# A change to a kernel

A Trainium2 kernel in Tile for eight cores. Each change is traced through the code before it is run; then its result is given, and at the end why.

## The reference

~~~python
import jax, jax.numpy as jnp
from jax import lax
import numpy as np
D_MODEL = 1024
BATCH = 1
SEQ = 1024
DEPTH = 1
CHUNK = 64
N_PREV_CHUNKS = 8
BAND_CHUNKS = N_PREV_CHUNKS + 1
N_HEADS = 16
HEAD_DIM = 64
D_ATTN = N_HEADS * HEAD_DIM
D_CONV = D_MODEL
CONV_WIDTH = 3
MAX_REL = 256
D_FF = 4 * D_MODEL
N_BRANCHES = 2
EPS = 1e-6
NEG_INF = -1e30
kernel_name = "chunk_causal_hybrid_attn_shortconv_block"
def rms_norm(x, g):
    xf = x.astype(jnp.float32)
    y = xf * lax.rsqrt(jnp.mean(xf * xf, axis=-1, keepdims=True) + EPS)
    return (y * g.astype(jnp.float32)).astype(x.dtype)
def chunk_band(t):
    b, nc, c, h, dh = t.shape
    tp = jnp.pad(t, ((0, 0), (N_PREV_CHUNKS, 0), (0, 0), (0, 0), (0, 0)))
    band = jnp.stack([tp[:, o:o + nc] for o in range(BAND_CHUNKS)], axis=2)
    return band.reshape(b, nc, BAND_CHUNKS * c, h, dh)
def chunked_relpos_attention(q, k, v, q_norm_g, k_norm_g, rel_bias):
    b, s, _ = q.shape
    nc = s // CHUNK
    kw = BAND_CHUNKS * CHUNK
    q = rms_norm(q.reshape(b, nc, CHUNK, N_HEADS, HEAD_DIM), q_norm_g)
    k = rms_norm(k.reshape(b, nc, CHUNK, N_HEADS, HEAD_DIM), k_norm_g)
    v = v.reshape(b, nc, CHUNK, N_HEADS, HEAD_DIM)
    kb = chunk_band(k)
    vb = chunk_band(v)
    q_idx = jnp.arange(CHUNK)[:, None]
    k_idx = jnp.arange(kw)[None, :]
    dist = q_idx - k_idx + N_PREV_CHUNKS * CHUNK
    rel_idx = jnp.clip(dist, -MAX_REL, MAX_REL) + MAX_REL
    bias = rel_bias[:, rel_idx].astype(jnp.float32)
    key_chunk = jnp.arange(nc)[:, None] + (jnp.arange(kw) // CHUNK)[None, :] - N_PREV_CHUNKS
    valid = key_chunk >= 0
    scale = HEAD_DIM ** -0.5
    scores = jnp.einsum('bnqhd,bnkhd->bnhqk', q, kb).astype(jnp.float32) * scale
    scores = scores + bias[None, None]
    scores = jnp.where(valid[None, :, None, None, :], scores, NEG_INF)
    probs = jax.nn.softmax(scores, axis=-1).astype(vb.dtype)
    out = jnp.einsum('bnhqk,bnkhd->bnqhd', probs, vb)
    return out.reshape(b, s, D_ATTN)
def gated_short_conv(bg, cg, xc, conv_w, conv_b):
    s = xc.shape[1]
    u = cg * xc
    up = jnp.pad(u, ((0, 0), (CONV_WIDTH - 1, 0), (0, 0)))
    conv = conv_b + sum(conv_w[j] * up[:, j:j + s] for j in range(CONV_WIDTH))
    return bg * conv
def setup_float32(seed: int = 0) -> dict:
    key = jax.random.key(0)
    ks = jax.random.split(key, 20)
    f32 = jnp.float32
    d_in = 3 * D_ATTN + 3 * D_CONV
    return {
        "x": jax.random.normal(ks[0], (BATCH, SEQ, D_MODEL), f32),
        "norm1_g": 1.0 + 0.05 * jax.random.normal(ks[1], (D_MODEL,), f32),
        "w_in": jax.random.normal(ks[2], (D_MODEL, d_in), f32) * D_MODEL ** -0.5,
        "q_norm_g": 1.0 + 0.05 * jax.random.normal(ks[3], (HEAD_DIM,), f32),
        "k_norm_g": 1.0 + 0.05 * jax.random.normal(ks[4], (HEAD_DIM,), f32),
        "rel_bias": 0.5 * jax.random.normal(ks[5], (N_HEADS, 2 * MAX_REL + 1), f32),
        "conv_w": jax.random.normal(ks[6], (CONV_WIDTH, D_CONV), f32) * CONV_WIDTH ** -0.5,
        "conv_b": 0.02 * jax.random.normal(ks[7], (D_CONV,), f32),
        "w_attn_proj": jax.random.normal(ks[8], (D_ATTN, D_MODEL), f32) * D_ATTN ** -0.5,
        "w_conv_proj": jax.random.normal(ks[9], (D_CONV, D_MODEL), f32) * D_CONV ** -0.5,
        "w_gate": jax.random.normal(ks[10], (D_MODEL, N_BRANCHES * D_MODEL), f32) * D_MODEL ** -0.5,
        "b_gate": 0.02 * jax.random.normal(ks[11], (N_BRANCHES * D_MODEL,), f32),
        "w_out": jax.random.normal(ks[12], (D_MODEL, D_MODEL), f32) * D_MODEL ** -0.5,
        "norm2_g": 1.0 + 0.05 * jax.random.normal(ks[13], (D_MODEL,), f32),
        "w_up": jax.random.normal(ks[14], (D_MODEL, D_FF), f32) * D_MODEL ** -0.5,
        "w_down": jax.random.normal(ks[15], (D_FF, D_MODEL), f32) * D_FF ** -0.5,
    }
def reference_float32(x, norm1_g, w_in, q_norm_g, k_norm_g, rel_bias, conv_w, conv_b,
              w_attn_proj, w_conv_proj, w_gate, b_gate, w_out, norm2_g, w_up, w_down):
    for _ in range(DEPTH):
        h = rms_norm(x, norm1_g)
        proj = jnp.einsum('bsd,de->bse', h, w_in)
        q, k, v, bg, cg, xc = jnp.split(
            proj,
            [D_ATTN, 2 * D_ATTN, 3 * D_ATTN,
             3 * D_ATTN + D_CONV, 3 * D_ATTN + 2 * D_CONV],
            axis=-1)
        y_attn = chunked_relpos_attention(q, k, v, q_norm_g, k_norm_g, rel_bias)
        y_conv = gated_short_conv(bg, cg, xc, conv_w, conv_b)
        y_attn = jnp.einsum('bse,ed->bsd', y_attn, w_attn_proj)
        y_conv = jnp.einsum('bse,ed->bsd', y_conv, w_conv_proj)
        gates = jax.nn.sigmoid(jnp.einsum('bsd,de->bse', h, w_gate) + b_gate)
        g_attn, g_conv = jnp.split(gates, 2, axis=-1)
        merged = g_attn * y_attn + g_conv * y_conv
        x = x + jnp.einsum('bsd,de->bse', merged, w_out)
        h2 = rms_norm(x, norm2_g)
        u = jnp.square(jax.nn.relu(jnp.einsum('bsd,df->bsf', h2, w_up)))
        x = x + jnp.einsum('bsf,fd->bsd', u, w_down)
    return x
_drawn_inputs = setup_float32
def setup_float32(seed=0):
    import zlib
    import numpy as np
    out = dict(_drawn_inputs(seed))
    spreads = {}
    factors = {'q_norm_g': 8.0, 'k_norm_g': 8.0, 'conv_b': 5.523, 'b_gate': 8.0}
    for name, (base, spread) in spreads.items():
        noise = np.random.default_rng([zlib.crc32(name.encode()), seed]).standard_normal(out[name].shape)
        drawn = base * np.exp(spread * noise) if base else spread * noise
        out[name] = __import__('jax').numpy.asarray(drawn.astype(out[name].dtype))
    for name, factor in factors.items():
        out[name] = (out[name] * factor).astype(out[name].dtype)
    return out
def setup_inputs():
    return {k: jnp.asarray(v).astype(jnp.bfloat16) for k, v in setup_float32(0).items()}
def reference(**inputs):
    out = reference_float32(**{k: v.astype(jnp.float32) for k, v in inputs.items()})
    return jax.tree.map(lambda v: v.astype(jnp.bfloat16), out)
~~~

## The kernel

This version passes the check below.

~~~python
import concourse.bass as bass
from concourse import mybir
from concourse.masks import make_identity
from concourse.kernels.custom_comms.mesh import (
    tile_mesh_allgather_device,
    tile_mesh_alltoall_device,
)
AF = mybir.ActivationFunctionType
ALU = mybir.AluOpType
BF = mybir.dt.bfloat16
F32 = mybir.dt.float32
GROUPS = [list(range(8))]
EPS = 1e-6
NEG = -1e30
def input_shard_spec():
    every = ("core_a", "core_b", "hbm")
    return {
        "rel_bias": (every, None),
        "conv_w": (None, every),
        "conv_b": (every,),
        "w_gate": (None, every),
        "b_gate": (every,),
    }
def kernel(tc, ins, outs):
    nc = tc.nc
    x, w_in = ins["x"][0], ins["w_in"]
    out = outs[0][0]
    with (
        tc.sbuf_pool(name="const", bufs=1) as cp,
        tc.sbuf_pool(name="work", bufs=2) as wp,
        tc.sbuf_pool(name="weights", bufs=14) as wc,
        tc.psum_pool(name="ps", bufs=2) as ps,
    ):
        def dep(inst, prev, kind, reason):
            tc.add_manual_dep(inst.ins, prev.ins.name,
                              mybir.DependencyInfo(kind, mybir.DependencyReason.DATA), reason=reason)
        bulk = []
        def load(dst, src, behind=None, eng=nc.sync):
            d = eng.dma_start(out=dst, in_=src)
            if behind:
                dep(d, behind, mybir.DependencyClass.Sync, "leave the queue to the exchange")
            depth = 6 if len(bulk) < 18 else 3
            if len(bulk) >= depth:
                dep(d, bulk[-depth], mybir.DependencyClass.Sync, "load pacing")
            bulk.append(d)
        def slot(name):
            return wc.tile([128, 4096], BF, name=name, tag="wch")
        ppid = nc.gpsimd.partition_id()
        xts = []
        xall = wp.tile([128, 8192], BF, name="xall", tag="xall", bufs=1)
        win_t = [slot("wqkv"), slot("wconv")]
        win = [t[:, 0:3072].rearrange("p (k j c) -> p k j c", k=8, j=3) for t in win_t]
        def load_x(i, eng=nc.sync):
            t = xall[:, i * 1024:(i + 1) * 1024]
            load(t, x[i * 128:(i + 1) * 128, :], eng=eng)
            xts.append(t)
        def load_win(j, a, b):
            load(win[j // 3][:, a:b, j % 3, :],
                 w_in[a * 128:b * 128, bass.ds(pid * 128 + j * 1024, 128)].rearrange("(k p) c -> p k c", p=128))
        load_x(0)
        pid = nc.sync.partition_id()
        load_x(1, nc.scalar)
        load_win(0, 0, 4)
        load_win(1, 0, 4)
        load_x(2)
        load_win(0, 4, 8)
        load_win(1, 4, 8)
        load_x(3)
        qkb = cp.tile([128, 2, 64], BF, name="qkb")
        nc.sync.dma_start(out=qkb[:, 0, :], in_=ins["q_norm_g"][:].unsqueeze(0).to_broadcast([128, 64]))
        nc.sync.dma_start(out=qkb[:, 1, :], in_=ins["k_norm_g"][:].unsqueeze(0).to_broadcast([128, 64]))
        load_win(2, 0, 8)
        prm = cp.tile([22, 128], BF, name="prm")
        for i in range(4, 8):
            load_x(i)
        for a, b, src in ((8, 16, ins["norm2_g"][:].rearrange("(k p) -> k p", p=128)),
                          (16, 18, ins["b_gate"][:].rearrange("(k p) -> k p", p=128)),
                          (18, 21, ins["conv_w"][:, :]), (21, 22, ins["conv_b"][:].unsqueeze(0))):
            nc.sync.dma_start(out=prm[a:b, :], in_=src)
        for j in (4, 5, 3):
            load_win(j, 0, 8)
        wg_t = cp.tile([128, 2, 4, 256], BF, name="wg")
        wg = [wg_t[:, a] for a in range(2)]
        load(wg_t[:].rearrange("p a k c -> p (a k) c"), ins["w_gate"][:, :].rearrange("(k p) c -> p k c", p=128))
        x_own = cp.tile([128, 1024], BF, name="x_own")
        def chunk(src, behind=None):
            t = slot("wch")
            p, a, b = src.shape
            v = t[:].rearrange("p (a b) -> p a b", a=a)
            load(v[:, 0:a // 2], src[:, 0:a // 2], behind)
            load(v[:, a // 2:a], src[:, a // 2:a])
            return v
        wz = cp.tile([128, 128], BF, name="wz")
        nc.vector.memset(wz[:], 0.0)
        warm = cp.tile([128, 1], F32, name="warm")
        nc.scalar.activation(warm[:], wz[:, 0:1], AF.Exp)
        nc.scalar.dma_start(out=prm[0:8, :], in_=ins["norm1_g"][:].rearrange("(k p) -> k p", p=128))
        wacc = ps.tile([128, 512], F32, name="wacc", tag="acc")
        for _ in range(36):
            nc.tensor.matmul(wacc[:, 0:128], lhsT=wz[:], rhs=wz[:], start=True, stop=True)
        half = cp.tile([128, 4], F32, name="half")
        nc.vector.memset(half[:], -0.5)
        qn = [cp.tile([128, 2, 128], BF, name=f"qn{b}") for b in range(2)]
        sqs = [cp.tile([128, 4, 65], F32, name=f"sqs{b}") for b in range(2)]
        for b in range(2):
            nc.vector.memset(sqs[b][:, :, 64:65], EPS)
        U = cp.tile([128, 1026], BF, name="U")
        nc.vector.memset(U[:, 0:2], 0.0)
        rbs = cp.tile([2, 512], BF, name="rbs")
        nc.gpsimd.dma_start(out=rbs[:, 0:384], in_=ins["rel_bias"][:, 129:513])
        ident = cp.tile([128, 128], BF, name="ident")
        make_identity(nc, ident[:])
        brev = wp.tile([128, 640], F32, name="brev", tag="t", bufs=3)[:].bitcast(BF)
        brev = brev[:, 0:768].rearrange("p (h j) -> p h j", h=2)
        def load_brev():
            nc.vector.tensor_copy(out=rbs[:, 384:512], in_=rbs[:, 383:384].to_broadcast([2, 128]))
            for h in range(2):
                r = rbs[h:h + 1, :]
                nc.gpsimd.dma_start(out=brev[:, h, :],
                                    in_=bass.AP(r.tensor, r.offset, [list(r.ap[0]), [1, 128], [1, 384]]))
        prmT = cp.tile([128, 22], F32, name="prmT")
        g1, g2, bgt, cw, cb = prmT[:, 0:8], prmT[:, 8:16], prmT[:, 16:18], prmT[:, 18:21], prmT[:, 21:22]
        hbg = cp.tile([128, 2], F32, name="hbg")
        def prm_T(a, b):
            ptp = ps.tile([128, 1024], BF, name="ptp", tag="att")
            nc.tensor.transpose(ptp[:, 0:b], prm[0:b, :], ident[0:b, 0:b])
            nc.vector.tensor_copy(out=prmT[:, a:b], in_=ptp[:, a:b])
            if b > 16:
                nc.vector.tensor_scalar(out=hbg[:], in0=bgt, scalar1=0.5, scalar2=None, op0=ALU.mult)
        snd_c = cp.tile([128, 8, 128], BF, name="snd_c")
        snd_a = cp.tile([128, 8, 128], BF, name="snd_a")
        hT = wp.tile([128, 8, 1024], BF, name="hT", tag="hT", bufs=1)
        dgs, pss = {}, {}
        SPLIT = 2
        def norm1(i):
            ss = wp.tile([128, 3], F32, name="ss", tag="ss", bufs=5)
            junk = snd_a[:].rearrange("p a b -> p (a b)")
            if i < SPLIT:
                n = 544
                nc.vector.tensor_tensor_reduce(out=snd_c[:].rearrange("p a b -> p (a b)")[:, n:1024], in0=xts[i][:, n:1024],
                                               in1=xts[i][:, n:1024], scale=1.0 / 1024, scalar=EPS, op0=ALU.mult, op1=ALU.add,
                                               accum_out=ss[:, 1:2])
                nc.scalar.activation(junk[:, 0:n], xts[i][:, 0:n], AF.Square, scale=1.0 / 32, accum_out=ss[:, 0:1])
                nc.gpsimd.tensor_tensor(out=ss[:, 1:2], in0=ss[:, 1:2], in1=ss[:, 0:1], op=ALU.add)
            else:
                nc.scalar.activation(junk, xts[i], AF.Square, scale=1.0 / 32, accum_out=ss[:, 0:1])
                nc.gpsimd.tensor_scalar(out=ss[:, 1:2], in0=ss[:, 0:1], scalar1=EPS, scalar2=None, op0=ALU.add)
            nc.gpsimd.tensor_tensor(out=ss[:, 2:3], in0=ss[:, 1:2], in1=half[:, 0:1], op=ALU.pow)
            dgs[i] = ss
            if i == 3 or i > 4:
                diag(i, nc.gpsimd)
        def diag(i, eng=nc.vector):
            dg = wp.tile([128, 128], BF, name="dg", tag="dg", bufs=3)
            eng.tensor_scalar(out=dg[:], in0=ident[:], scalar1=dgs[i][:, 2:3], scalar2=None, op0=ALU.mult)
            dgs[i] = dg
        def make_hT_mm(i):
            tp = ps.tile([128, 8, 128], F32, name="htp", tag="sc")
            for k in range(8):
                nc.tensor.matmul(tp[:, k, :], lhsT=xts[i][:, k * 128:(k + 1) * 128], rhs=dgs[i][:], start=True, stop=True)
            pss["h", i] = tp
        def make_hT_out(i):
            tp = pss["h", i]
            n = 4 if i < 5 else 8
            for k in range(0, 8, n):
                nc.vector.tensor_tensor(out=hT[:, k:k + n, i * 128:(i + 1) * 128], in0=tp[:, k:k + n, :],
                                        in1=g1[:, k:k + n].unsqueeze(2).to_broadcast([128, n, 128]), op=ALU.mult)
        QKT = cp.tile([128, 2, 1024], BF, name="QKT")
        V = cp.tile([128, 8, 2, 65], BF, name="V")
        nc.gpsimd.memset(V[:, :, :, 64:65], 1.0)
        gqk = cp.tile([128, 64], F32, name="gqk")
        VA = 3
        def qkv_mm(i):
            if i == VA - 1:
                acc = ps.tile([128, 1024], BF, name="qkv", tag="att")[:].bitcast(F32)
            else:
                acc = ps.tile([128, 512], F32, name="qkv", tag="acc")
            n = 256 if i < VA else 384
            for k in range(8):
                nc.tensor.matmul(acc[:, 0:n], lhsT=hT[:, k, i * 128:(i + 1) * 128],
                                 rhs=win[0][:, k].rearrange("p j c -> p (j c)")[:, 0:n], start=(k == 0), stop=(k == 7))
            pss[i] = acc
        def v_first(ii):
            if ii[0] == 0:
                pss["v"] = ps.tile([128, 1024], F32, name="vacc", tag="sc")
            acc = pss["v"]
            for i in ii:
                for k in range(8):
                    nc.tensor.matmul(acc[:, i * 128:(i + 1) * 128], lhsT=hT[:, k, i * 128:(i + 1) * 128],
                                     rhs=win[0][:, k, 2, :], start=(k == 0), stop=(k == 7))
        def v_out():
            acc = pss["v"]
            nc.scalar.copy(V[:, 0:VA, :, 0:64], acc[:, 0:VA * 128].rearrange("p (i h d) -> p i h d", i=VA, h=2))
        rqs = {}
        def qkv_sq(i):
            acc, sq = pss[i], sqs[i % 2]
            nc.scalar.activation(sq[:, :, 0:64], acc[:, 0:256].rearrange("p (a b) -> p a b", a=4), AF.Square, scale=0.125)
            if i >= VA:
                nc.scalar.copy(V[:, i, :, 0:64], acc[:, 256:384].rearrange("p (h d) -> p h d", h=2))
            rq = wp.tile([128, 4], F32, name="rq", tag="rq", bufs=3)
            rqs[i] = rq
        def qkv_sum(i):
            rq, sq = rqs[i], sqs[i % 2]
            nc.vector.tensor_reduce(out=rq[:], in_=sq[:], axis=mybir.AxisListType.X, op=ALU.add)
            nc.gpsimd.tensor_tensor(out=rq[:], in0=rq[:], in1=half[:], op=ALU.pow)
        def qk_norm(i):
            acc, q, rq = pss[i], qn[i % 2], rqs[i]
            for h in range(2):
                nc.vector.scalar_tensor_tensor(out=q[:, 0, h * 64:(h + 1) * 64], in0=acc[:, h * 64:(h + 1) * 64],
                                               scalar=rq[:, h:h + 1], in1=gqk[:], op0=ALU.mult, op1=ALU.mult)
            nc.vector.tensor_tensor(out=q[:, 1, :].rearrange("p (h d) -> p h d", h=2),
                                    in0=acc[:, 128:256].rearrange("p (h d) -> p h d", h=2),
                                    in1=rq[:, 2:4].unsqueeze(2).to_broadcast([128, 2, 64]), op=ALU.mult)
        def qk_T(i):
            if i < 6:
                tp = ps.tile([128, 1024], BF, name="qkt", tag="att")
            else:
                tp = ps.tile([128, 512], F32, name="qkt", tag="acc")[:].bitcast(BF)
            for j in range(2):
                nc.tensor.transpose(tp[:, j * 128:(j + 1) * 128], qn[i % 2][:, j, :], ident[:])
            nc.scalar.copy(QKT[:, :, i * 128:(i + 1) * 128], tp[:, 0:256].rearrange("p (j t) -> p j t", j=2))
        bias = cp.tile([128, 2, 640], BF, name="bias")
        def make_bias():
            nc.gpsimd.tensor_copy(out=bias[:, :, 256:640], in_=brev[:, :, ::-1])
            nc.gpsimd.tensor_copy(out=bias[:, :, 0:256], in_=brev[:, :, 383:384].to_broadcast([128, 2, 256]))
            nc.gpsimd.memset(bias[0:64, :, 576:640], NEG)
            nc.gpsimd.memset(bias[64:128, :, 0:64], NEG)
        rcv_c = cp.tile([128, 8, 128], BF, name="rcv_c")
        rcv_a = cp.tile([128, 8, 128], BF, name="rcv_a")
        cst = {}
        def proj_T(w, j, th, early, mid=None):
            if early:
                acc = ps.tile([128, 1024], F32, name="cacc", tag="sc")[:, 0:512]
            else:
                acc = ps.tile([128, 512], F32, name="cacc", tag="acc")[:]
            for k in range(8):
                nc.tensor.matmul(acc, lhsT=w[k // 4][:, k % 4, j * 128:(j + 1) * 128], rhs=hT[:, k, th * 512:(th + 1) * 512],
                                 start=(k == 0), stop=(k == 7))
                if k == 3:
                    yield
                    if mid:
                        mid()
                    yield
            yield
            cst["acc"] = acc
        wcn = [win_t[1][:, a * 1536:(a + 1) * 1536].rearrange("p (k c) -> p k c", k=4) for a in range(2)]
        def conv_cg(th, early=False):
            yield from proj_T(wcn, 1, th, early)
            cgs = wp.tile([128, 512], F32, name="cgs", tag="f512", bufs=4)
            nc.scalar.copy(cgs[:], cst["acc"])
            cst["cg"] = cgs
        def conv_xc(th, early=False):
            yield from proj_T(wcn, 2, th, early)
            o = th * 512
            nc.vector.tensor_tensor(out=U[:, 2 + o:2 + o + 512], in0=cst["acc"], in1=cst["cg"][:], op=ALU.mult)
            t1 = wp.tile([128, 512], F32, name="t1", tag="f512", bufs=4)
            nc.gpsimd.tensor_scalar(out=t1[:], in0=U[:, o + 2:o + 514], scalar1=cw[:, 2:3], scalar2=cb,
                                    op0=ALU.mult, op1=ALU.add)
            for w in (1,) if early else (1, 0):
                t2 = wp.tile([128, 512], F32, name="t2", tag="f512", bufs=4)
                nc.gpsimd.tensor_scalar(out=t2[:], in0=U[:, o + w:o + w + 512], scalar1=cw[:, w:w + 1], scalar2=0.0,
                                        op0=ALU.mult, op1=ALU.add)
                nc.gpsimd.tensor_tensor(out=t1[:], in0=t1[:], in1=t2[:], op=ALU.add)
            cst["t1"] = t1
        def conv_bg(th, early=False):
            o = th * 512
            def taps():
                t1 = cst["t1"]
                nc.vector.scalar_tensor_tensor(out=t1[:], in0=U[:, o:o + 512], scalar=cw[:, 0:1], in1=t1[:],
                                               op0=ALU.mult, op1=ALU.add)
            yield from proj_T(wcn, 0, th, early, taps if early else None)
            nc.vector.tensor_tensor(out=snd_c[:, th * 4:th * 4 + 4, :].rearrange("p a b -> p (a b)"),
                                    in0=cst["acc"], in1=cst["t1"][:], op=ALU.mult)
            if th == 1:
                tile_mesh_alltoall_device(tc, rcv_c[:], snd_c[:], "R p S f -> S p R f", replica_groups=GROUPS, stream="c")
        def gate(j, th, early=False):
            yield from proj_T(wg, j, th, early)
            tg = wp.tile([128, 512], F32, name="tg", tag="f512", bufs=4)
            nc.scalar.activation(tg[:], cst["acc"], AF.Tanh, bias=hbg[:, j:j + 1], scale=0.5)
            cst["gate"] = nc.gpsimd.tensor_scalar(out=part(0, 16).rearrange("p (s j) f -> p s (j f)", j=2)[:, th * 4:th * 4 + 4, j * 128:(j + 1) * 128],
                                    in0=tg[:].rearrange("p (a b) -> p a b", a=4), scalar1=0.5, scalar2=0.5,
                                    op0=ALU.mult, op1=ALU.add)
            if j == 1 and th == 1:
                tile_mesh_alltoall_device(tc, part(16, 16).rearrange("p (r j) f -> p r (j f)", r=8),
                                          part(0, 16).rearrange("p (s j) f -> p s (j f)", s=8),
                                          "R p S f -> S p R f", replica_groups=GROUPS, stream="g")
        def drain(g):
            for _ in g:
                pass
        def step(g):
            if g is not None:
                next(g, None)
        def span(qb):
            nk = min(qb + 1, 5)
            return nk, nk * 128
        def score_mm(qb):
            nk, W = span(qb)
            k0 = (qb + 1 - nk) * 128
            scs = []
            for h in range(2):
                if qb < 4 and h == 1:
                    scs.append(scs[0][:, 512:1024])
                else:
                    scs.append(ps.tile([128, 1024], F32, name="sc", tag="sc"))
            for a in range(0, W, 512):
                n = min(512, W - a)
                for h in range(2):
                    r = slice(h * 64, h * 64 + 64)
                    nc.tensor.matmul(scs[h][:, a:a + n], lhsT=QKT[r, 0, qb * 128:(qb + 1) * 128],
                                     rhs=QKT[r, 1, k0 + a:k0 + a + n], start=True, stop=True)
            return dict(qb=qb, sc=scs, t=[], nm=[], P=[])
        def score_max(st, h):
            nk, W = span(st["qb"])
            t = wp.tile([128, 640], F32, name="t", tag="t", bufs=3)
            nm = wp.tile([128, 1], F32, name="nm", tag="nm", bufs=4)
            nc.vector.tensor_tensor_reduce(out=t[:, 0:W], in0=st["sc"][h][:, 0:W], in1=bias[:, h, 640 - W:640],
                                           scale=-1.0, scalar=3e38, op0=ALU.add, op1=ALU.min, accum_out=nm[:])
            st["t"].append(t)
            st["nm"].append(nm)
        def score_exp(st, h):
            nk, W = span(st["qb"])
            P = wp.tile([128, 640], BF, name="P", tag="P", bufs=4)
            nc.scalar.activation(P[:, 0:W], st["t"][h][:, 0:W], AF.Exp, bias=st["nm"][h][:], scale=-1.0)
            st["P"].append(P)
        def out_T(st):
            qb = st["qb"]
            tp = ps.tile([128, 512], F32, name="ot", tag="acc")[:].bitcast(BF)
            nc.tensor.transpose(tp[:, 0:128], st["ob"][:].rearrange("p h d -> p (h d)"), ident[:])
            nc.scalar.copy(snd_a[:, qb, :], tp[:, 0:128])
        def attend(pst, st, nst, fill, whole, hook=None):
            qb = st["qb"]
            nk, W = span(qb)
            if nst:
                score_max(nst, 0)
            if not nst:
                step(fill)
            at, PTs = [], []
            for h in range(2):
                if h == 1 and qb < 2:
                    at.append(at[0][:, W:2 * W])
                else:
                    at.append(ps.tile([128, 1024], BF, name="att", tag="att")[:])
                for j in range(nk):
                    nc.tensor.transpose(at[h][:, j * 128:(j + 1) * 128], st["P"][h][:, j * 128:(j + 1) * 128], ident[:])
                PTs.append(wp.tile([128, 640], BF, name="PT", tag="PT"))
                if h == 0 and pst:
                    out_T(pst)
            nc.vector.tensor_copy(out=PTs[0][:, 0:W], in_=at[0][:, 0:W])
            nc.scalar.copy(PTs[1][:, 0:W], at[1][:, 0:W])
            if nst:
                score_max(nst, 1)
                score_exp(nst, 0)
                score_exp(nst, 1)
            step(fill)
            if whole:
                step(fill)
                step(fill)
            o = at[0][:, 704:964].bitcast(F32).rearrange("p (h d) -> p h d", h=2)
            for h in range(2):
                for j in range(nk):
                    nc.tensor.matmul(o[:, h, :], lhsT=PTs[h][:, j * 128:(j + 1) * 128],
                                     rhs=V[:, qb + 1 - nk + j, h, :], start=(j == 0), stop=(j == nk - 1))
            if hook:
                hook()
            rr = wp.tile([128, 2], F32, name="rr", tag="rr")
            nc.vector.reciprocal(rr[:].unsqueeze(2), o[:, :, 64:65])
            st["ob"] = ob = wp.tile([128, 2, 64], BF, name="ob", tag="ob")
            nc.vector.tensor_tensor(out=ob[:], in0=o[:, :, 0:64],
                                    in1=rr[:].unsqueeze(2).to_broadcast([128, 2, 64]), op=ALU.mult)
            step(fill)
        wcv = []
        first_mm = []
        def proj_own(w, rcv, a, tag):
            acc = ps.tile([128, 512 if tag == "acc" else 1024], F32, name="pacc", tag=tag)
            acc = acc[:, 0:512].rearrange("p (a b) -> p a b", a=4)
            for j in range(4):
                for k in range(8):
                    mm = nc.tensor.matmul(acc[:, j, :], lhsT=w[k // 4][:, k % 4, (a * 4 + j) * 128:(a * 4 + j + 1) * 128],
                                     rhs=rcv[:, k, :], start=(k == 0), stop=(k == 7))
                    if rcv is rcv_a and not first_mm:
                        first_mm.append(mm)
                yield
            cst["acc"] = acc
        bg1, g00, g10 = conv_bg(1), gate(0, 0), gate(1, 0)
        fills = [conv_cg(1), conv_xc(1), g00, g00, bg1, bg1, g10, g10]
        cg0, xc0, bg0 = conv_cg(0, True), conv_xc(0, True), conv_bg(0, True)
        early_at = {4: (cg0, cg0), 5: (cg0, cg0, xc0, xc0), 6: (xc0, xc0, bg0), 7: (bg0,)}
        with tc.manual_schedule():
            norm1(0)
            norm1(1)
            load_brev()
            diag(0)
            prm_T(0, 8)
            st = pst = None
            for s in range(11):
                if s == VA:
                    v_first((0, 1))
                    qkv_mm(2)
                if s == 2:
                    qkv_sum(0)
                if s == 2:
                    qkv_mm(s - 1)
                if s < 8:
                    make_hT_mm(s)
                if s == VA:
                    v_first((2,))
                    norm1(5)
                    v_out()
                if s == 8:
                    st = score_mm(0)
                if s >= 9:
                    nst = score_mm(s - 8)
                    attend(pst, st, nst, fills[s - 9], True, (lambda: qk_norm(7)) if s == 9 else None)
                    pst, st = st, nst
                    qk_T(s - 3)
                if s + 2 < 8 and s > 3:
                    norm1(s + 2)
                if s == 3:
                    nc.vector.scalar_tensor_tensor(out=gqk[:], in0=qkb[:, 0, :], scalar=0.125, in1=qkb[:, 1, :],
                                                   op0=ALU.mult, op1=ALU.mult)
                    qk_norm(0)
                    diag(4)
                if s in (1, 2, 3, 4):
                    make_hT_out(s)
                if s == 1:
                    norm1(2)
                if s + 1 < 3:
                    diag(s + 1)
                if s < 8 and s not in (1, 2, 3, 4):
                    make_hT_out(s)
                if s == 8:
                    for h in range(2):
                        score_max(st, h)
                        score_exp(st, h)
                    step(bg0)
                if 3 <= s < 9:
                    qk_norm(s - 2)
                if s == 7:
                    step(bg0)
                if 1 <= s < 9:
                    if s not in (2, VA):
                        qkv_mm(s - 1)
                    if s == 3:
                        qk_T(0)
                    qkv_sq(s - 1)
                    if s > 3:
                        qk_T(s - 3)
                    if s in (1, 2):
                        norm1(s + 2)
                    if s > 1:
                        qkv_sum(s - 1)
                if s == 6:
                    prm_T(8, 22)
                for e in early_at.get(s, ()):
                    step(e)
                if s == 5:
                    make_bias()
            nc.gpsimd.tensor_copy(out=x_own[:], in_=xall[:, bass.ds(ppid * 1024, 1024)])
        def rows(w, n):
            r = 1024 // n
            return [chunk(ins[w][k * r:(k + 1) * r, :].rearrange("(k p) c -> p k c", p=128)) for k in range(n)]
        wcv.extend(rows("w_conv_proj", 2))
        wat = rows("w_attn_proj", 2)
        wou = rows("w_out", 2)
        late = wp.tile([128, 8192], BF, name="late", tag="xall", bufs=1)
        def part(a, n):
            return late[:, a * 128:(a + n) * 128].rearrange("p (a b) -> p a b", a=n)
        rcv_g = part(16, 16)
        uT, mc, mT, x2T = part(0, 32), part(32, 8), part(40, 8), part(48, 8)
        x2 = late[:, 7168:8192]
        ENG = mybir.EngineType
        with tc.manual_schedule(engines={ENG.PE, ENG.Activation, ENG.DVE}):
            for qb in range(2, 8):
                nst = score_mm(qb + 1) if qb < 7 else None
                attend(pst, st, nst, fills[qb], False)
                pst, st = st, nst
            drain(gate(0, 1))
            out_T(pst)
        tile_mesh_alltoall_device(tc, rcv_a[:], snd_a[:], "R p S f -> S p R f", replica_groups=GROUPS, stream="a")
        with tc.manual_schedule(engines={ENG.PE, ENG.DVE}):
            drain(gate(1, 1, True))
            ycs = []
            for a in range(2):
                drain(proj_own(wcv, rcv_c, a, "acc"))
                ycs.append(wp.tile([128, 4, 128], BF, name="yc", tag="yc"))
                nc.scalar.copy(ycs[a][:], cst["acc"])
            for a in range(2):
                drain(proj_own(wat, rcv_a, a, "sc"))
                s = slice(a * 4, a * 4 + 4)
                nc.vector.tensor_tensor(out=mc[:, s, :], in0=ycs[a][:], in1=rcv_g[:, 8 + a * 4:12 + a * 4, :], op=ALU.mult)
                m1 = wp.tile([128, 4, 128], BF, name="m1", tag="m1")
                nc.vector.tensor_tensor(out=m1[:], in0=cst["acc"], in1=rcv_g[:, s, :], op=ALU.mult)
                nc.vector.tensor_tensor(out=mT[:, s, :], in0=m1[:], in1=mc[:, s, :], op=ALU.add)
        wu = [chunk(ins["w_up"][:, c * 512:(c + 1) * 512].rearrange("(k p) f -> p k f", p=128), cst["gate"] if c == 7 else None)
              for c in range(8)]
        ss2 = cp.tile([128, 4], F32, name="ss2")
        xo = [ps.tile([128, 1024], F32, name="xo", tag="sc")[:, 0:512],
              ps.tile([128, 1024], BF, name="xo", tag="att")[:].bitcast(F32)]
        def out_mm(n, ks):
            for k in ks:
                nc.tensor.matmul(xo[n], lhsT=mT[:, k, :], rhs=wou[k // 4][:, k % 4, n * 512:(n + 1) * 512],
                                 start=(k == 0), stop=(k == 7))
        def up_mm(acc, c, ks):
            for f in range(4):
                for k in ks:
                    nc.tensor.matmul(acc[:, f * 128:(f + 1) * 128], lhsT=wu[c][:, k, f * 128:(f + 1) * 128],
                                     rhs=x2T[:, k, :], start=(k == 0 and f == 0), stop=(k == 7 and f == 3))
        def x2_add(n):
            cs = slice(n * 512, (n + 1) * 512)
            nc.vector.tensor_tensor(out=x2[:, cs], in0=xo[n], in1=x_own[:, cs], op=ALU.add)
        def x2_T(n):
            tp = ps.tile([128, 1024], BF, name="x2t", tag="att")
            for k in range(4):
                nc.tensor.transpose(tp[:, k * 128:(k + 1) * 128], x2[:, (n * 4 + k) * 128:(n * 4 + k + 1) * 128], ident[:])
            ks = slice(n * 4, n * 4 + 4)
            nc.vector.tensor_tensor(out=x2T[:, ks, :], in0=tp[:, 0:512].rearrange("p (a b) -> p a b", a=4),
                                    in1=g2[:, ks].unsqueeze(2).to_broadcast([128, 4, 128]), op=ALU.mult)
        uaccs = [ps.tile([128, 512], F32, name="uacc", tag="acc") for _ in range(2)]
        with tc.manual_schedule(engines={ENG.PE, ENG.DVE}):
            out_mm(0, range(4))
            out_mm(1, range(1))
            out_mm(0, range(4, 8))
            x2_add(0)
            out_mm(1, range(1, 5))
            x2_T(0)
            out_mm(1, range(5, 8))
            x2_add(1)
            up_mm(uaccs[0], 0, range(4))
            x2_T(1)
            up_mm(uaccs[1], 1, range(4))
            up_mm(uaccs[0], 0, range(4, 8))
            up_mm(uaccs[1], 1, range(4, 8))
        for n in range(2):
            nc.scalar.activation(snd_c[:, n * 4:n * 4 + 4, :].rearrange("p a b -> p (a b)"), x2[:, n * 512:(n + 1) * 512], AF.Square, accum_out=ss2[:, n:n + 1])
        r2 = cp.tile([128, 1], F32, name="r2")
        nc.vector.tensor_tensor(out=ss2[:, 2:3], in0=ss2[:, 0:1], in1=ss2[:, 1:2], op=ALU.add)
        nc.vector.tensor_scalar(out=ss2[:, 3:4], in0=ss2[:, 2:3], scalar1=1.0 / 1024, scalar2=EPS,
                                op0=ALU.mult, op1=ALU.add)
        nc.vector.reciprocal(r2[:], ss2[:, 3:4])
        for c in range(8):
            if c < 2:
                acc = uaccs[c]
            else:
                acc = ps.tile([128, 512], F32, name="uacc", tag="acc")
                up_mm(acc, c, range(8))
            r = wp.tile([128, 512], F32, name="r", tag="f512", bufs=4)
            nc.scalar.activation(r[:], acc[:], AF.Relu)
            nc.vector.tensor_tensor(out=uT[:, c * 4:c * 4 + 4, :].rearrange("p a b -> p (a b)"), in0=r[:], in1=r[:],
                                    op=ALU.mult)
        wds = [[chunk(ins["w_down"][c * 2048:(c + 1) * 2048, b * 256:(b + 1) * 256].rearrange("(k p) f -> p k f", p=128),
                      first_mm[0] if b == 0 and c == 0 else None) for c in range(2)] for b in range(4)]
        full_t = wp.tile([128, 8192], BF, name="full", tag="hT", bufs=1)
        pieces = ((0, 256), (256, 256), (512, 256), (768, 192), (960, 64))
        fulls = [full_t[:, 8 * (c0 - c0 % 256):8 * (c0 - c0 % 256 + 256)].rearrange("p (r f) -> p r f", r=8)
                 [:, :, c0 % 256:c0 % 256 + w] for c0, w in pieces]
        with tc.collective(replica_groups=GROUPS, shared_outs=fulls, sems=len(pieces)) as cc:
            for (c0, w), full, sem in zip(pieces, fulls, cc.sems):
                cs = slice(c0, c0 + w)
                acc = ps.tile([128, 512], F32, name="dacc", tag="acc")
                for kk in range(32):
                    nc.tensor.matmul(acc[:, 0:w], lhsT=uT[:, kk, :],
                                     rhs=wds[c0 // 256][kk // 16][:, kk % 16, c0 % 256:c0 % 256 + w],
                                     start=(kk == 0), stop=(kk == 31))
                ob = wp.tile([128, 256], BF, name="obuf", tag="obuf", bufs=5)
                last = nc.vector.scalar_tensor_tensor(out=ob[:, 0:w], in0=acc[:, 0:w], scalar=r2[:], in1=x2[:, cs],
                                                      op0=ALU.mult, op1=ALU.add)
                inc = cc.remote_dma_broadcast_einops(full, ob[:, 0:w], remote_sem=sem, repeat="R p f -> S p R f")
                cc.wait_inc(sem, inc, acquire=[full])
                for b in {0: (0,), 256: (256,), 960: (512, 768)}.get(c0, ()):
                    d = nc.scalar.dma_start(out=out[:, b:b + 256].rearrange("(r p) f -> p r f", p=128),
                                            in_=full_t[:, 8 * b:8 * b + 2048].rearrange("p (r f) -> p r f", r=8))
                    if b == 512:
                        dep(d, last, mybir.DependencyClass.Sync, "leave the queue to the last broadcast")
~~~

## The check

Each version is built for the chip and then run in the instruction-level simulator with its race detector on. The run must end, and the outputs must be finite and agree with the reference within bounds. A version can fail by a data race, a semaphore race, a deadlock, NaN or inf, wrong values, a read of memory that it has not written, or a refusal by the build. The simulator fills memory that was never written with NaN and refuses most reads of bytes that still belong to an earlier tile. Tile gives a tile its slot at its first write; tiles of one tag take their slots in the order in which the code first writes them, while other ready work may be reordered; a deadlock over slots is found when the kernel is built. The race detector takes semaphore waits and drains, with what follows from them, as order. Queue order serves between TensorE's matmuls and transposes, except in the row-tile case below; on another engine it does not order a compute instruction's write after an earlier compute instruction's read, whatever the distance. It also counts as data races, when nothing orders them, two engines on one PSUM bank and 32-partition quadrant, reads included; two matmuls from different row tiles of one tiling mode into one bank and quadrant; and two Pool instructions in which different Q7 cores both read or both write the same 16 partitions, the cores being counted from each operand's start partition. A wait on an engine's compute instruction covers its earlier compute instructions. Most reads of SBUF or PSUM bytes last written under another tensor's name are refused, padding included.

## Change 1, to the kernel above

~~~diff
--- before.py
+++ after.py
@@ -66,10 +66,10 @@
         load_win(0, 4, 8)
         load_win(1, 4, 8)
         load_x(3)
+        load_win(2, 0, 8)
         qkb = cp.tile([128, 2, 64], BF, name="qkb")
         nc.sync.dma_start(out=qkb[:, 0, :], in_=ins["q_norm_g"][:].unsqueeze(0).to_broadcast([128, 64]))
         nc.sync.dma_start(out=qkb[:, 1, :], in_=ins["k_norm_g"][:].unsqueeze(0).to_broadcast([128, 64]))
-        load_win(2, 0, 8)
         prm = cp.tile([22, 128], BF, name="prm")
         for i in range(4, 8):
             load_x(i)
@@ -181,7 +181,7 @@
             pss[i] = acc
         def v_first(ii):
             if ii[0] == 0:
-                pss["v"] = ps.tile([128, 1024], F32, name="vacc", tag="sc")
+                pss["v"] = ps.tile([128, 1024], BF, name="vacc", tag="att")[:].bitcast(F32)
             acc = pss["v"]
             for i in ii:
                 for k in range(8):
@@ -439,9 +439,9 @@
                 if 1 <= s < 9:
                     if s not in (2, VA):
                         qkv_mm(s - 1)
-                    if s == 3:
+                    qkv_sq(s - 1)
+                    if s == 4:
                         qk_T(0)
-                    qkv_sq(s - 1)
                     if s > 3:
                         qk_T(s - 3)
                     if s in (1, 2):
~~~

### Trace

1. The hunks.
   - Hunk 1: `load_win(2, 0, 8)` moves ahead of the two `qkb` DMAs. It touches the sync queue, `win_t[0]` and the pacing list `bulk`.
   - Hunk 2: `vacc` goes from tag "sc" (fp32, 4 KiB, two banks) to tag "att" (BF [128, 1024], 2 KiB, one bank) with a bitcast to F32.
   - Hunk 3: `qkv_sq(s - 1)` comes ahead of the lone `qk_T(0)`, whose condition turns from `s == 3` into `s == 4`. It touches `qn`, `QKT`, tag "att", and the PE and ACT order.

2. Hunk 1: does the pacing change? The `qkb` DMAs call `nc.sync.dma_start` directly and never enter `bulk`, so the list keeps its sequence and every `bulk[-depth]` names the same load. `qkb` is still written before `gqk` reads it at s=3, a tracked dependency. Nothing breaks here.

3. Hunk 2, shape: 1024 BF elements are 2048 bytes, hence 512 fp32 columns. `v_first` writes `acc[:, i * 128:(i + 1) * 128]` for i=0, 1, 2, so columns 0 to 383, and `v_out` reads `acc[:, 0:VA * 128]`, the same 384. The tile stays in one bank. The total remains 2 (acc) + 4 (sc) + 2 (att) = 8 banks.

4. Do the three groups in that bank disturb each other? Each `start=True` clears the bank's written bits but not its data, as the Trainium skill's PSUM page states. Group i=0 ends at k=7 before i=1 starts, and i=2 starts after both. No open group loses its bits, and `v_out` reads finished data.

5. Could the "att" slots deadlock? First writes in order: `ptp`, `vacc` (s=3), `qkv` of i=2 (s=3), `qkt` 0 and `qkt` 1 (s=4), `qkt` 2 (s=5).
   - `vacc` takes the second slot. `qkv` 2 takes `ptp`'s, freed by the early copy into `prmT`.
   - `qkt` 0 needs `vacc` freed: `v_out` on ACT at s=3 does that, after `v_first((2,))`.
   - `qkt` 1 needs `qkv` 2 freed: `qkv_sq(2)` at s=3 and `qk_norm(2)` at s=4 both stand earlier in the order.
   - `qkt` 2 waits for the ACT copy of `qkt` 0.
   No cycle appears.

6. Tag "sc" loses one tile. The order becomes htp2, htp3, htp4, `cacc` of cg0, htp5. `make_hT_out(4)` frees htp4 before htp5 is first written, and `cacc` keeps the other slot until its copy at s=5. This closes too.

7. Hunk 3: which block does `qn[0]` hold when `qk_T(0)` runs? `qk_norm(i)` writes `qn[i % 2]`, and `qk_T(i)` reads `qn[i % 2][:, j, :]`.
   - s=3: the explicit `qk_norm(0)` writes `qn[0]`; `qk_norm(s - 2)` = `qk_norm(1)` writes `qn[1]`. The old `qk_T(0)` stood later in this trip and read block 0.
   - s=4, new order: under `if 3 <= s < 9`, `qk_norm(2)` writes `qn[0]`, all 128 rows and both halves. Only then, in the `1 <= s < 9` block, come `qkv_mm(3)`, `qkv_sq(3)`, `qk_T(0)` and `qk_T(1)`.
   So `qk_T(0)` reads `qn[0]` after the write for i=2.

8. Might the dependencies restore the old value? `qn` is two plain constant tiles without rotation. Tile tracks in program order, so the transpose waits for the latest write, that of `qk_norm(2)`. No race results; the order is definite and gives block 2.

9. Consequence by index: `QKT[:, :, 0:128]` receives q and k of tokens 256 to 383.
   - s=4: `qk_T(1)` reads `qn[1]` from `qk_norm(1)`, correct.
   - s=5: `qk_norm(3)` writes `qn[1]`; `qk_T(2)` reads `qn[0]`, correct, so columns 256 to 383 repeat the same data.
   - s=8: `qk_T(5)` reads `qn[1]` from `qk_norm(5)`, correct.
   No later line rewrites columns 0 to 127.

10. Size: `score_mm(0)` uses wrong queries and keys for all of block 0, and qb=1 to 4 use wrong keys for block 0 against the right `V`. The norm gains are scaled by 8 each, so the softmax is sharp and picks different V rows. The attention branch passes gates, `w_out` and the MLP at order one. All values stay finite.

11. Weighing: the slot move and the load move hold. The delayed transpose reads an overwritten buffer on every schedule, with proper synchronisation and initialised bytes. The forecast is finite, wrong outputs, chiefly in the first 128 rows.

Verdict before the run: it gives wrong values (chance of passing: 2 in 100).

### Result

The version gave wrong values.

~~~text
AssertionError: relative error 3.660669e-01 > 2e-2
assert 0.36606694000854356 < 0.02
~~~

## Trying a fix

Steps 7 to 9 found this fault; relative error 3.660669e-01 against 2e-2 is its finite wrong output. `if s == 4:` is the line at fault. `qk_T(0)` must precede `qk_norm(2)`, so only its condition returns to `s == 3`; `qkv_sq(s - 1)` stays ahead.

~~~diff
--- before.py
+++ after.py
@@ -441,5 +441,5 @@
                         qkv_mm(s - 1)
                     qkv_sq(s - 1)
-                    if s == 4:
+                    if s == 3:
                         qk_T(0)
                     if s > 3:
~~~

At s=3 `qk_T(0)` reads block 0 from `qn[0]`, and `qk_norm(2)` overwrites it only at s=4. The risk is the "att" tag, now first written by `vacc`, `qkv` 2 and `qkt` 0 in one trip. `v_out()` stands before `qk_T(0)` and frees `vacc`; `qk_norm(2)` frees `qkv` 2 before `qkt` 1. No cycle shows, and the other hunks hold, so a pass is likely. Chance of passing: 94 in 100.

The patched version passed the check.

The run confirms that the patch cures the fault; the patched version was not run on a chip. `qkv_sq(s - 1)` still precedes `qk_T(0)`, and the first two hunks stay. The patch gives up the move of that transpose to s=4. By the code, a place in trip s=4 ahead of `qk_norm(s - 2)` would also read block 0 and keep that move. No run tested any hunk alone.

## Why change 1 failed

The deciding rule comes from the code: a buffer chosen by `i % 2` must be read before the write two blocks later. Before the change, `if s == 3:` put `qk_T(0)` one trip ahead of that write. Tile's tracked order follows the code, so a chip would read the same overwritten buffer and give wrong results (not run).

The trace in hindsight. The forecast was right, and step 7 decided it by setting `qk_norm(2)` ahead of `qk_T(0)` at s=4; step 8, which holds, showed the order to be definite.

The recount agrees: 2048 bytes for `vacc`, 384 columns used, eight banks, and four steps of `cg0` over s=4 and s=5. `qb=4` has k0 = 0, so it still includes block 0. In the patched version `qkt` 0 is first written at s=3 instead of s=4, still after `v_out()`, so the "att" order of step 5 stays free of a cycle.

The patched version passed with hunks 1 and 2 in it, so together with it the load move and the `vacc` move hold for this check. Step 11's "chiefly in the first 128 rows" is an estimate: the message gives one total error, and rows up to 639 also see wrong keys.

To carry over. When a call that reads a hand-rotated buffer, such as `qn[i % 2]`, is delayed, within a loop trip or across trips, list the writes to the same parity that it moves past, in code order, and check that none of them refills the buffer before the read.
